# A change to a kernel

A Trainium2 kernel in raw Bass. Each change is traced through the code before it is run; then its result is given, and at the end why.

## The inputs

From the reference program:

~~~python
D_MODEL = 1024
BATCH = 1
SEQ = 256
DEPTH = 2
N_A_LAYERS = DEPTH // 2
N_B_LAYERS = DEPTH - N_A_LAYERS
PLE_DIM = 256
D_FF = 2816
EPS = 1e-6
N_SUBNORMS = 8
MLSTM_HEADS = 4
MLSTM_DV = D_MODEL // MLSTM_HEADS
MLSTM_DK = MLSTM_DV // 2
MLSTM_CHUNK = 128
MLSTM_QK_W = MLSTM_HEADS * MLSTM_DK
MLSTM_IN = 2 * MLSTM_QK_W + 2 * D_MODEL + 2 * MLSTM_HEADS
DIFF_HEAD_DIM = 64
DIFF_HEADS = D_MODEL // (2 * DIFF_HEAD_DIM)
Q_BLOCK = 128
DEPTH_2 = 1
N_HEADS = 16
HEAD_DIM = 64
ATTN_WIDTH = N_HEADS * HEAD_DIM
MOBA_BLOCK = 256
MOBA_TOPK = 3
MOBA_QBLOCK = 32
SSD_EXPAND = 2
SSD_INNER = SSD_EXPAND * D_MODEL
SSD_HEAD_DIM = 64
SSD_HEADS = SSD_INNER // SSD_HEAD_DIM
SSD_GROUPS = 8
SSD_STATE = 128
SSD_CONV = 4
SSD_CHUNK = 256
SSD_GN = SSD_GROUPS * SSD_STATE
SSD_CONV_CH = SSD_INNER + 2 * SSD_GN
PEER_HEADS = 8
PEER_NKEYS = 128
PEER_EXPERTS = PEER_NKEYS * PEER_NKEYS
PEER_QDIM = 256
PEER_TOPK = 16
PEER_TBLOCK = 128
N_BRANCH = 2
DEPTH_3 = 1
CHUNK = 64
D_RNN = 1280
def setup_inputs(seed=0):
    out = dict(first_inputs(seed))
    for name, value in second_inputs(seed + 1).items():
        if name != "x":
            out[name + "_2"] = value
    for name, value in third_inputs(seed + 2).items():
        if name != "x":
            out[name + "_3"] = value
    return out
def setup_inputs(seed=0):
    import zlib
    import numpy as np
    out = dict(_drawn_inputs(seed))
    spreads = {}
    factors = {'norm1_g_2': 6.719,
     'q_norm_g_2': 8.0,
     'k_norm_g_2': 8.0,
     'conv_b_2': 7.612,
     'd_skip_2': 28.792,
     'ssd_norm_g_2': 8.0,
     'norm2_g_2': 8.0,
     'w_peer_q_2': 3.027,
     'peer_keys1_2': 3.084,
     'peer_keys2_2': 3.102,
     'peer_u_2': 3.336,
     'peer_v_2': 3.048,
     'mix_norm_post_3': 16.594,
     'conv_a_b_3': 4.171,
     'b_rg_a_3': 64.0,
     'b_rg_x_3': 64.0,
     'b_merge_3': 64.0,
     'ffn_norm_post_3': 17.246,
     'conv_f_b_3': 26.649,
     'mix_norm_pre_3': 3.971,
     'ffn_norm_pre_3': 3.968}
    for name, (base, spread) in spreads.items():
        noise = np.random.default_rng([zlib.crc32(name.encode()), seed]).standard_normal(out[name].shape)
        drawn = base * np.exp(spread * noise) if base else spread * noise
        out[name] = jnp.asarray(drawn.astype(out[name].dtype))
    for name, factor in factors.items():
        out[name] = (out[name] * factor).astype(out[name].dtype)
    return out
~~~

## The kernel

This version passes the check below. Parts that the changes do not touch are left out, as marked.

~~~python
import math
from contextlib import ExitStack
import numpy as np
import concourse.bass as bass
from concourse import mybir
F32 = mybir.dt.float32
F32R = mybir.dt.float32r
BF16 = mybir.dt.bfloat16
U32 = mybir.dt.uint32
ALU = mybir.AluOpType
ACT = mybir.ActivationFunctionType
AX = mybir.AxisListType
# ... lines 13 to 17 left out
SELECTED = 72
# ... lines 19 to 23 left out
COLS = [
# ... lines 25 to 27 left out
    ("aw", 40, 128), ("ab", 10, 128), ("ra", 10, 128), ("rx", 10, 128),
# ... lines 29 to 40 left out
    def mark(self, name=None):
        self.n += self.step
        if name is not None:
            if name in self.fresh:
                raise ValueError(f"{self.sem.name}: {name} twice")
            self.fresh.add(name)
            self.at[name] = self.n
        return self.sem, self.step
    def need(self, name):
        return self.sem, self.at[name] if self.known else self.at.get(name, 0)
# ... lines 51 to 64 left out
    def of(self, name):
        return self.where[name][0]
    def done(self, name):
        return self.emptied[self.where[name][0]], 1
    def gone(self, name):
        b, turn = self.where[name]
        return self.emptied[b], turn
# ... lines 72 to 74 left out
    def wait_ge(self, sem, value):
        if value > self.seen.get(sem.name, 0):
            self.h.wait_ge(sem, value)
            self.seen[sem.name] = value
# ... lines 79 to 192 left out
    at["pr.u"] = len(out)
    for n in range(0, 128, 2):
        out.append(((8, 256), d["uT"][n // 2], [(128, g * 128, 256, 8, 128) for g in range(2)]))
    at["down pr"] = len(out)
    down(d["peer_v_2"][0], 128)
    w = d["w_in_3"][0]
    features(w, 1280, 4)
    features(w, 0, 10)
    features(w, 1792, 6)
    small(d["w_fo"], 0, 1, 96)
    features(w, 2560, 8)
    features(w, 3584, 8)
    tokens(w, 4608, 1024)
    tokens(w, 5648, 1024)
    tokens(d["w_proj_a_3"][0], 0, 1024, KT=10)
    tokens(w, 6672, 1024)
    tokens(d["w_proj_b_3"][0], 0, 1024)
    at["down m3"] = len(out)
    down(d["w_out_3"][0], 8)
    gated(d["w_up_3"][0], 24, 3072)
    at["down f3"] = len(out)
    down(d["w_down_3"][0], 24)
    return out, at
def groups_of(n):
    def until(m):
        return min(max(m - FIRST_HOT, 0) * 64 // (LAST_HOT - FIRST_HOT), 64)
    return range(until(n), until(n + 1))
def hot_at(n):
# ... lines 221 to 226 stand in the diff
    "vec", "var", "row_sum", "xn_part", "x_sum", "x_var", "xn_low", "x_turned", "hid", "ffn_lo", "out_lo",
    "prob", "part", "chan",
    "act", "square", "x_square", "xn_high", "turn_hi", "hid_hi", "out_hi", "expd", "gated", "beside",
    "pow", "pool",
    "mm",
]
DMAS = ["ident_in", "cols_in", "const", "x_in0", "x_in1", "pin", "lam_in", "dist_in", "keys_in", "spilled", "refilled", "rg_in", "merge_in",
        "stored", "gb0", "gb1"]
class Program:
    def __init__(self, nc, d, out, mem, ctx, marks, known):
        self.nc, self.d, self.out = nc, d, out
        (self.raw, self.halves, self.AR, self.part_at, self.XX, self.XF, self.cols, self.ident,
         self.identb, self.sel, self.iota, self.mask, self.st, self.xsel, self.first, self.ps, self.spill) = mem
        self.X = (self.XX[:, 0], self.XX[:, 1])
        sem = lambda n: ctx.enter_context(nc.semaphore(n))
        self.s = {n: Signal(sem(n), marks.setdefault(n, {}), known) for n in SIGNALS}
        self.dma = {n: Signal(sem("dma_" + n), marks.setdefault(n, {}), known, 16) for n in DMAS}
        self.raw_in = [sem(f"raw{r}_in") for r in range(NRAW)]
        self.hi_made, self.lo_made, self.piece_read = sem("hi_made"), sem("lo_made"), sem("piece_read")
        self.lo_pool = sem("lo_pool")
        emptied = [sem(f"emptied{b}") for b in range(8)]
        self.main = Banks([0, 1, 2, 3], emptied)
        self.aux = Banks([4, 5, 6, 7], emptied)
        self.left, self.right = Banks([1, 2], emptied), Banks([3, 0], emptied)
        self.late = Banks([3, 0, 1, 2], emptied)
        self.left.turn = self.right.turn = self.late.turn = self.main.turn
        self.full, self.row_read = {}, {}
        self.chunks, self.chunk_at = weight_chunks(d)
# ... lines 255 to 268 left out
                aside[end + 4 + i] = at, first + 4 + i if key == "p0" else end - 1
            if key in FOLLOW:
                for i in range(4):
                    kept[end + i] = end + 3
            if key == "p1":
                for i, (at, m) in enumerate(((5120, -3), (11264, -3), (16384, 4), (18432, 5))):
                    aside[end + 4 + i] = at, first + m
                for i in range(8):
                    kept[end + i] = end + 7
        self.home, self.before_in_ring, last = [], [], {}
        for n in range(len(self.pieces)):
            if n in aside:
                self.home.append((aside[n][0], None))
                self.before_in_ring.append(aside[n][1])
                continue
            r = sum(h[1] is not None for h in self.home) % NPIECE
            self.home.append((None, r))
            self.before_in_ring.append(last.get(r))
            last[r] = n
        self.upto = []
        done = made = -1
        for n in range(len(self.pieces)):
            while done + 1 < min(len(self.pieces), n + AHEAD + 8):
                b = self.before_in_ring[done + 1]
                if b is not None and kept.get(b, b) >= n:
                    break
                done += 1
            made = min(done, n + AHEAD if made < 0 else made + (2 if n in down_of or made < n + AHEAD else 1))
# ... lines 297 to 303 stand in the diff
        for c in range(len(self.chunks)):
            free = [r for r in range(NRAW) if r < 2 or not u + SELECTED // 2 <= c < u + 66]
            r = min(free, key=lambda r: -1 if used[r] is None else used[r])
            count[r] += 1
            self.slot.append(r)
            self.loads.append(count[r])
            self.before.append(used[r])
            used[r] = c
        self.hot_after = max(c for c in range(u + SELECTED // 2) if self.slot[c] == 2)
        self.x = self.AR[:, XAT:XAT + 2048].rearrange("p (j n) -> p j n", j=2)
        self.XN = self.ar(30720, 2, 1024)
        self.half = self.st[:, 0:16]
        self.rows_of = {}
    def ar(self, off, *shape):
        n = int(np.prod(shape))
        v = self.AR[:, off:off + n]
        if len(shape) == 2:
            v = v.rearrange("p (a b) -> p a b", b=shape[1])
        if len(shape) == 3:
            v = v.rearrange("p (a b c) -> p a b c", b=shape[1], c=shape[2])
        return v
    def pair(self, off, n, lo=None):
        return tuple(self.part_at(o, n * 256)[:, :].rearrange("p (a b) -> p a b", b=256)
                     for o in (off, off + n * 256 if lo is None else lo))
    def col(self, name, i=0, w=1):
        o, _, p = COL[name]
        return self.cols[0:p, o + i:o + i + w]
    def piece(self, m):
        c, i = self.pieces[m]
        p, off, stride, a, b = self.chunks[c][2][i]
        r = self.slot[c]
        if stride == b:
            src = self.raw[0:p, r, off:off + a * b].rearrange("p (a b) -> p a b", b=b)
        else:
            src = self.raw[0:p, r, 0:a * stride].rearrange("p (a b) -> p a b", b=stride)[:, :, off:off + b]
        off, n = self.home[m]
        z = self.part_at(off, 2 * PIECE)[0:p, :].rearrange("p (h n) -> p h n", h=2) if n is None else self.halves[0:p, n]
        hi, lo = (z[:, q, 0:a * b].rearrange("p (a b) -> p a b", b=b) for q in range(2))
        return src, hi, lo
    def next_four(self, key):
        return self.first_after[key] + (9 if key in ("f01", "f11") else 3)
    def by_tokens(self, key, j):
        return self.ar(20480, 2, 512)[:, j, :] if key == "f10" else self.XN[:, j, 0:512]
    def wide_banks(self, f):
        return (self.main, self.aux)[f // 2 % 2]
    def tile_banks(self, key, a, f):
        return self.main if (key, a, f) == ("f10", "g", 2) else self.wide_banks(f)
    def gate_banks(self, c, j):
        return self.main if (c, j) == (0, 1) else self.aux
    def df_banks(self, stage, h):
        return self.aux if h < {"s": 6, "t": 4, "v": 3}[stage] else self.main
    def lo_of(self, n):
        if n in self.on_pool:
            return self.lo_pool, self.on_pool.index(n) + 1
        return self.lo_made, n + 1 - sum(m < n for m in self.on_pool)
    def chunk_halved(self, c):
# ... lines 360 to 365 stand in the diff
        return self.ps[:, b, :].rearrange("p (a c) -> p a c", c=256)[:, :, 0:128]
    def odd_heads(self, key, c):
        off = {"df": 24576, "m2": 17408, "m3": 10496}[key] + c * 256
        return self.ar(16448 if key == "m3" and c == 6 else off, 2, 256)
    def half_q(self, key, at, c, odd):
        return self.odd_heads(key, c - c % 2)[:, c % 2, :] if odd else self.ar(at + c * 256, 256)
    def gb(self, slot):
        return self.AR[:, 28672 + slot * 1024:28672 + (slot + 1) * 1024]
ROW_LOADS = ["f00", "ml", "f01", "p0", "f10", "df", "f11", "p1", "misc", "m3", "f3"]
ROW_NAME = {"f00": "g01", "ml": "g03", "f01": "g05", "p0": "g07", "f10": "g11", "df": "g13",
            "f11": "g15", "p1": "g17", "misc": "misc", "m3": "mpost", "f3": "fpost"}
PIECES_OUT = {"f00": 22, "ml": 8, "f01": 22, "p0": 8, "f10": 22, "df": 8, "f11": 22, "p1": 8, "m2": 8,
              "pr": 128, "m3": 8, "f3": 24}
LATE = {"f00": 6, "ml": 5, "f01": 5, "p0": 8, "f10": 5, "df": 5, "f11": 5, "p1": 8, "m2": 3, "pr": 4, "m3": 5, "f3": 3}
ASIDE = {"f00": (23552, 13312, 15360, 17408, 19456, 21504), "ml": (20608, 22656, 0, 4096, 6144),
         "f01": (14848, 16896, 18944, 20992, 23040), "p0": ((7168, -3), (9216, -3), 16384, 18432, 20480, 22528),
         "f10": (13312, 20480, 22528, 24576, 0), "df": (13312, 15360, 17408, 24576, 0),
         "f11": (14848, 16896, 18944, 20992, 23040), "p1": ((7168, -3), (9216, -3), 16384, 18432, 20480, 22528),
         "m2": (0, 12288, 23552),
         "pr": (0, 2048, 4096, 6144), "m3": (4096, 6144, 8192, 10240, 22656)}
FOLLOW = {"f00": (15360, 21504), "ml": (20608, 22656), "p0": (16384, 18432), "df": (15360, 17408), "m2": (0, 12288),
          "pr": (4096, 6144), "m3": (10240, 22656)}
FACTOR = {"f00": 0.5, "f01": 0.5, "f10": 0.5, "f11": 0.5}
def tensor_engine(k):
    nc, ps, X, d = k.nc, k.ps, k.X, k.d
    mm, transpose = nc.tensor.matmul, nc.tensor.transpose
    pe, main, aux, s = On(nc.tensor), k.main, k.aux, k.s
    ident, identb, wide_banks = k.ident, k.identb, k.wide_banks
# ... lines 394 to 404 left out
        k.full[name] = s["mm"].last()
# ... lines 406 to 420 left out
        def of(c, j=None, high=False):
            c0 = c - c % per
            if high:
                return [s["turn_hi"].need((key, j, c))]
            return [banks[i].gone((key, i, c0)) if c % per == per - 1 else s["x_turned"].need((key, i, c))
                    for i in ((0, 1) if j is None else (j,))]
# ... lines 427 to 440 left out
        def of(c):
            if c % 2 == 0:
                return [s["x_turned"].need((key, c))]
            return [(banks if c < 8 else aux).gone((key, c - c % 2))]
# ... lines 445 to 506 left out
    def rows_mm(bs, n, hi, lo, act, k0, a, width, first, last, ready, js=(0, 1), half=None, sides=None):
# ... lines 508 to 511 left out
        for q, (wv, xv) in enumerate(order):
            if wv is lo:
                pe.wait_ge(*k.lo_of(n))
            for t in range(a):
                for need in ready(k0 + t) if half is None else ready(k0 + t, half, xv is xh):
                    pe.wait_ge(*need)
                for j in js:
                    for h in range(width // 512) if sides is None else sides:
# ... lines 520 to 551 left out
    def down(key, KT, act, ready, ring=32, before=nothing):
        bs = [aux.take(pe, (key, "o", i)) for i in range(4)]
        kept = []
        def products(t, n, hi, lo, js=(0, 1), sides=None):
            tile, at = ((k.first[:, 0], k.first[:, 1]), 0) if key == "pr" and t == 0 else (act, t % ring)
            return rows_mm(bs, n, hi, lo, tile, at, 1, 1024, t == 0, t == KT - 1,
                           lambda _: ready(t), js, sides=sides)
# ... lines 559 to 563 left out
        for j in range(2):
            for sides in ((0, 1),) if (key, j) == ("df", 0) else ((0,), (1,)):
                for t in range(KT - LATE[key], KT):
                    if j == 0 and 0 in sides:
                        before(t)
                        kept.append((t, *weights()))
                    ins = products(*kept[t - KT + LATE[key]], (j,), sides)
                    if j and 1 in sides:
                        ins.then_inc(k.piece_read, 1)
                if j and 1 in sides:
                    k.full[key, "o", 1, 1] = k.piece_read, kept[-1][1] + 1
                else:
                    for h in sides[:1]:
                        filled((key, "o", j, h), ins)
                    for h in sides[1:]:
# ... lines 579 to 588 left out
    def wide(key, banks, ready):
        n, hi, lo = weights()
        o = ps[:, banks.take(pe, key), :]
        for q in range(8):
            for need in ready(q):
                pe.wait_ge(*need)
            if q == 7:
                pe.wait_ge(*k.lo_of(n))
                for p in range(8):
                    mm(o[:, 0:256], lo[:, p, :], X[0][:, p, :], start=False, stop=False)
            ins = mm(o.rearrange("p (h t) -> p h t", t=256), hi[:, q, :], k.XX[:, :, q, :], start=q == 0, stop=q == 7)
        ins.then_inc(k.piece_read, 1)
        k.full[key] = k.piece_read, n + 1
# ... lines 602 to 622 left out
    def gated(key, nf, ready, second=None, third=nothing):
# ... lines 624 to 627 left out
        for f in range(2 if second else 0, nf, 2):
            for a in "gu":
                if key != "f3":
                    for g in range(0 if six and (a, f) == ("g", 2) else 2):
                        wide((key, a, f + g), wide_banks(f), ready)
# ... lines 633 to 643 left out
    def hidden(key):
# ... lines 645 to 652 left out
    def ffn(key, prev, third=nothing):
# ... lines 654 to 662 left out
        down(key, 22, k.pair(0, 22), hidden(key))
# ... lines 664 to 672 left out
    def mlstm(prev):
        turn_half("ml.x", prev, 0)
        rx = turned_x("ml.x")
# ... lines 676 to 718 left out
        first = four("ml.q", X, rx, lambda: turn_half("ml.x", prev, 1))
        small("ml", 2, 4, rx)
        turn_back("ml.q", first, (("ml.q", 0), ("ml.q", 2)))
        features("ml.k", 4, X, rx)
        pe.begin(decays(), 2)
        tokens("ml.v", 1024, X, rx)
# ... lines 725 to 734 left out
        for i in range(8):
# ... lines 736 to 742 left out
            rows_mm(bs, n, hi, lo, X, k0, 2, 512, k0 == 0, k0 == 6, rx).then_inc(k.piece_read, 1)
# ... lines 744 to 752 left out
    def ple(key, prev, turn_next):
        tokens(key + ".e", 1024, k.pair(13824, 2), lambda c: [s["vec"].need(key + ".p")], KT=2)
        turn_half(key + ".x", prev, 0)
        rx = turned_x(key + ".x")
        kept = []
        for j in range(2):
            for c in range(2):
# ... lines 760 to 762 left out
                for i in range(4):
# ... lines 764 to 768 left out
                    ins = rows_mm((b, b), n, hi, lo, X, 2 * i, 2, 512, i == 0, i == 3, rx, (j,), j)
# ... lines 770 to 776 left out
    def turn_prob(name, D, need, banks=aux):
# ... lines 778 to 873 left out
    def mix2(prev):
        rx = turned_x("m2.x")
# ... lines 876 to 878 left out
        tokens_by_halves("m2.q", X, rx, lambda: turn_half("m2.x", prev, 1))
        tokens("m2.k", 1024, X, rx)
        tokens("m2.v", 1024, X, rx)
# ... lines 882 to 908 left out
        tokens("m2.z", 2048, X, rx)
        tokens("m2.ga", 1024, X, rx)
# ... lines 911 to 916 left out
        small("m2", 1, 96, rx)
# ... lines 918 to 937 left out
        for f in range(0, 32, 2):
            b = main.take(pe, ("m2.c", f))
            for g in range(2):
                n, hi, lo = weights()
                ins = tile_mms(ps[:, b, g * 256:g * 256 + 256], n, hi, lo, X, 0, 8, True, True, rx)
# ... lines 943 to 984 left out
        for i in range(8):
# ... lines 986 to 993 left out
            rows_mm(bs, n, hi, lo, X, k0, 2, 512, k0 == 0, k0 == 6, rx).then_inc(k.piece_read, 1)
# ... lines 995 to 1021 left out
    def peer(prev):
        turn_half("pr.x", prev, 0)
        rx = turned_x("pr.x")
        B0 = 88 * 256
        qT, k1, k2 = k.ar(B0, 16, 256), k.ar(B0 - 2048, 8, 128), k.ar(B0 - 1024, 8, 128)
        first = four("pr.q", X, rx, lambda: turn_half("pr.x", prev, 1))
        for f in range(4, 16):
            wide(("pr.q", f), main, rx)
            if f == 5:
                turn_back("pr.q", first, (("pr.q", 0), ("pr.q", 2)))
        pe.wait_ge(*k.dma["keys_in"].need(2))
        for j in range(2):
            for sd in range(2):
                for h0 in (0, 4):
                    b = main.take(pe, ("pr.s", j, sd, h0))
                    pe.wait_ge(*main.gone(("pr.q", 2)))
                    pe.wait_ge(*main.gone(("pr.q", 7 if h0 == 0 else 15)))
                    for h in range(h0, h0 + 4):
                        ins = mm(ps[:, b, (h - h0) * 128:(h - h0 + 1) * 128],
                                 qT[:, 2 * h + sd, j * 128:(j + 1) * 128], (k1, k2)[sd][:, h, :],
                                 start=True, stop=True)
                    filled(("pr.s", j, sd, h0), ins)
        sel = k.AR[:, B0 + 3072:B0 + 3840].rearrange("p (w j n) -> p w j n", w=3, n=128)
        OA, OB = k.hot()
        def selected():
            b0, b1 = aux.take(pe, ("pr", "sel", 0)), aux.take(pe, ("pr", "sel", 1))
            pe.wait_ge(*s["vec"].need("pr.sel"))
            for q in range(3):
                bb, oo = (b0, q * 256) if q < 2 else (b1, 0)
                for j in range(2):
                    ins = transpose(ps[:, bb, oo + j * 128:oo + j * 128 + 128], sel[:, q, j], ident[:])
            filled(("pr", "sel"), ins)
        def weigh(g):
            b = aux.take(pe, ("pr.w", g))
            pe.wait_ge(*s["prob"].need(("pr.hot", g)))
            pe.wait_ge(*s["pool"].need(("pr.hot", g)))
            pe.wait_ge(*s["act"].need(("pr.hot", g)))
            for q in range(4):
# ... lines 1060 to 1066 stand in the diff
            o = n % 2 * 256
            ins = tile_mms(ps[:, b, o:o + 256], m, hi, lo, X, 0, 8, True, True, rx)
            ins.then_inc(k.piece_read, 1)
            if n % 2:
                k.full["pr.u", n - 1] = k.piece_read, m + 1
            if n == SELECTED:
                selected()
            for g in groups_of(n):
                weigh(g)
        down("pr", 128, X, lambda t: [s["part"].need(("pr.v", t))], ring=8)
    def mix3(prev):
        turn_half("m3.x", prev, 0)
        rx = turned_x("m3.x")
        xc, wrg = k.ar(0, 10, 256), (k.ar(17536, 26, 128), k.ar(20864, 26, 128))
        first = four("m3.ga", X, rx, lambda: turn_half("m3.x", prev, 1))
        features("m3.xa", 10, X, rx, behind=lambda: turn_back("m3.ga", first, (("m3.ga", 0), ("m3.ga", 2))))
        features("m3.ga", 10, X, rx, start=4)
        small("m3", 1, 96, rx)
        pe.wait_ge(*k.dma["rg_in"].need(1))
        pe.wait_ge(*main.gone(("m3.xa", 8)))
        for f in range(0, 10, 2):
            for i in range(2):
                b = main.take(pe, ("m3.rg", f, i))
                for g in range(2):
                    band = [(n, c) for n, (o, c) in enumerate(BAND) if o == f + g]
                    for n, c in band:
                        ins = mm(ps[:, b, g * 256:g * 256 + 256], wrg[i][:, n, :], xc[:, c, :],
                                 start=n == band[0][0], stop=n == band[-1][0])
# ... lines 1095 to 1097 left out
        features("m3.q", 8, X, rx)
        features("m3.k", 8, X, rx)
        tokens("m3.v", 1024, X, rx)
# ... lines 1101 to 1115 left out
        tokens("m3.g0", 1024, X, rx)
        tokens("m3.pa", 1024, k.pair(4096, 10), lambda c: [s["out_lo"].need(("m3.ya", c - c % 5))], KT=10)
        tokens("m3.g1", 1024, X, rx)
# ... lines 1119 to 1141 left out
    def ffn3(prev):
        turn_half("f3.x", prev, 0)
        gated("f3", 24, turned_x("f3.x"), lambda: turn_half("f3.x", prev, 1))
        down("f3", 24, k.pair(0, 24), hidden("f3"))
# ... lines 1146 to 1195 left out
def gpsimd_engine(k):
    nc, d, dma, s = k.nc, k.d, k.dma, k.s
    gp = On(nc.gpsimd)
    load = nc.gpsimd.dma_start
    st, half = k.st, k.half
    def inverse_root(dst, src, need, name):
        gp.wait_ge(*need)
        nc.gpsimd.tensor_tensor(dst, src, half[:, 0:src.shape[1]], ALU.pow).then_inc(*s["pow"].mark(name))
    def lower(n):
        src, hi, lo = k.piece(n)
        gp.wait_ge(k.hi_made, n + 1)
        nc.gpsimd.tensor_tensor(lo, src, hi.bitcast(F32), ALU.subtract).then_inc(k.lo_pool, 1)
    def residual(key, row, more):
# ... lines 1209 to 1215 left out
        if key == "m3":
            lower(k.next_four(key) - 1)
# ... lines 1218 to 1220 left out
    def normed(prev):
        for j in range(2):
            gp.wait_ge(*s["xn_low"].need((prev, j)))
            gp.wait_ge(*s["xn_high"].need((prev, j)))
    for j in range(2):
        inverse_root(st[:, 28 + j:29 + j], st[:, 26 + j:27 + j], s["x_var"].need(("in", j)), ("in", j))
    lower(0)
# ... lines 1228 to 1236 left out
    residual("p0", True, True)
    residual("f10", True, True)
    normed("f10")
    load(k.ar(12288, 256), d["rpack"][ROWS.index("misc"), 0:256].partition_broadcast(128)) \
        .then_inc(*dma["lam_in"].mark("lam"))
    sm = k.ar(12544, 64)
    for h in range(8):
        inverse_root(sm[:, 32 + 2 * h:34 + 2 * h], sm[:, 8 + 2 * h:10 + 2 * h], s["var"].need(("df.h", h)),
                     ("df.h", h))
    residual("df", True, True)
    normed("df")
    load(k.ar(13312, 2, 256), d["pT"][1]).then_inc(*dma["pin"].mark(1))
    residual("f11", True, True)
    residual("p1", True, True)
    normed("p1")
    load(k.ar(10240, 384), d["kpack"][:, 512:896]).then_inc(*dma["dist_in"].mark("dist"))
    sm = k.ar(10624, 128)
    for i in range(2):
        for j in range(2):
            o = 32 * i + 16 * j
            inverse_root(sm[:, 64 + o:80 + o], sm[:, o:o + 16], s["var"].need(("m2.qk", i)), ("m2.qk", i, j))
    cc = k.ar(25088, 256)
    for g in range(8):
        n = 2 * g
        inverse_root(cc[:, 144 + n:146 + n], cc[:, 128 + n:130 + n], s["var"].need(("m2.g", g)), ("m2.g", g))
    residual("m2", False, True)
    normed("m2")
    load(k.spill, k.x).then_inc(*dma["spilled"].mark("x"))
# ... lines 1265 to 1272 stand in the diff
    for need in k.chunk_halved(k.hot_after):
        gp.wait_ge(*need)
    for g in range(64):
        if g >= 2:
            gp.wait_ge(*k.full["pr.w", g - 2])
        for q in (2, 3):
            nc.gpsimd.tensor_scalar(OA[:, g % 2, q, :], k.iota[:], ih1[:, 4 * g + q:4 * g + q + 1],
                                    gw[:, 4 * g + q:4 * g + q + 1], ALU.is_equal, ALU.mult)
        nc.gpsimd.tensor_scalar(OB[:, g % 2, 0, :], k.iota[:], ih2[:, 4 * g:4 * g + 1], None, ALU.is_equal) \
            .then_inc(*s["pool"].mark(("pr.hot", g)))
    gp.wait_ge(*k.full["pr", "k", 111])
    gp.wait_ge(*dma["spilled"].need("x"))
    load(k.x, k.spill).then_inc(*dma["refilled"].mark("x"))
    residual("pr", False, True)
    normed("pr")
    for i in range(2):
        load(k.ar((17536, 20864)[i], 26, 128), d["rg"][i]).then_inc(*dma["rg_in"].mark(i))
    gp.wait_ge(*k.full["m3.ga", 2])
    for i in range(2):
        load(k.XN[:, i], d["rpack"][ROWS.index(f"merge{i}"), :].partition_broadcast(128)) \
            .then_inc(*dma["merge_in"].mark(i))
    residual("m3", True, True)
    residual("f3", True, False)
def vector_engine(k):
    nc, ps, X, st, x, XN, d = k.nc, k.ps, k.X, k.st, k.x, k.XN, k.d
    v, main, aux, s, full = On(nc.vector), k.main, k.aux, k.s, k.full
    te = nc.vector
    step = s["vec"]
    v.made = 0
    col, half = k.col, k.half
    def low_to(m):
        while v.made <= min(m, len(k.pieces) - 1):
            if v.made not in k.on_pool:
# ... lines 1306 to 1331 left out
        def of(j, tiles=range(8)):
            ts = slice(j * 128, (j + 1) * 128)
            for c in tiles:
                c0 = c - c % per
                b = banks[j].of((key, j, c0))
                v.wait_ge(*s["turn_hi"].need((key, j, c0 + per - 1)))
                te.scalar_tensor_tensor(lo[:, c, ts], ps[:, b, (c - c0) * 128:(c - c0) * 128 + 128], g(c),
                                        hi[:, c, ts].bitcast(F32), ALU.mult, ALU.subtract) \
                    .then_inc(*(banks[j].done((key, j, c0)) if c == c0 + per - 1 else s["x_turned"].mark((key, j, c))))
        return of
    def residual(key, src, banks, row, factor, more, arrive, pre=nothing):
        sides = [(h, slice(h * 512, (h + 1) * 512)) for h in range(2)]
# ... lines 1344 to 1347 left out
        def weighted(j, h):
# ... lines 1349 to 1352 left out
            hs = sides[h][1]
# ... lines 1354 to 1360 left out
        def summed(j):
            v.wait_ge(*s["pow"].need((key, j)))
            for h, hs in sides:
                v.wait_ge(*(aux.gone((key, "o", 2 * j + h)) if banks else s["row_sum"].need((key, "r", j, h))))
                te.scalar_tensor_tensor(x[:, j, hs], XN[:, j, hs], st[:, 26 + j:27 + j], x[:, j, hs], ALU.mult, ALU.add) \
                    .then_inc(*s["x_sum"].mark((key, j, h)))
        def added(j):
            for h, hs in sides:
# ... lines 1369 to 1383 left out
        if not banks:
            n = k.next_four(key)
# ... lines 1386 to 1389 left out
            summed(0)
# ... lines 1391 to 1397 left out
            if key == "p0":
# ... lines 1399 to 1404 left out
                summed(1)
# ... lines 1406 to 1419 left out
            summed(1)
# ... lines 1421 to 1430 left out
        if row:
# ... lines 1432 to 1434 left out
            summed(0)
        else:
            added(0)
        if key == "df":
            low_to(k.next_four(key) - 1)
        if key == "m3":
            low_to(k.next_four(key))
# ... lines 1442 to 1448 left out
        if key in ("f01", "f11"):
            summed(1)
            low_to(k.next_four(key) - 4)
# ... lines 1452 to 1454 left out
            low_to(k.next_four(key) - 2)
            return
        low_to(k.next_four(key) if more else -1)
        if row:
            summed(1)
# ... lines 1460 to 1488 left out
    def down(key, KT, row, factor, more=True, each=None):
# ... lines 1490 to 1496 left out
        if key != "df":
            low_to(k.next_four(key) - 1 if key == "m3" else k.upto[v.cur - 1])
# ... lines 1499 to 1502 left out
    def hidden(key, nf, product, hT, hb, third=lambda: None, added=None):
# ... lines 1504 to 1526 left out
    def ffn(key, between=None, third=lambda: None):
# ... lines 1528 to 1550 left out
        hidden(key, 22, product, k.pair(0, 22), hb, third, added)
# ... lines 1552 to 2080 left out
    def peer(prev):
# ... lines 2082 to 2172 left out
                             bc(st[:, 80:96].unsqueeze(2), [128, 16, 16]), ALU.mult).then_inc(*step.mark("pr.sel"))
            yield 256
        seT = k.xsel[:]
        ih1, gw = seT[:, 0:256], seT[:, 512:768]
        OA, _ = k.hot()
        def selected():
            v.wait_ge(*full["pr", "sel"])
            te.tensor_copy(seT[:, 0:512], ps[:, aux.of(("pr", "sel", 0)), :]).then_inc(*aux.done(("pr", "sel", 0)))
            te.tensor_copy(seT[:, 512:768], ps[:, aux.of(("pr", "sel", 1)), 0:256]) \
                .then_inc(*aux.done(("pr", "sel", 1)))
            v.wait_ge(*aux.gone(("pr", "sel", 1)))
            for need in k.chunk_halved(k.hot_after):
                v.wait_ge(*need)
        def hot(g):
            if g >= 2:
                v.wait_ge(*full["pr.w", g - 2])
            for q in range(2):
                c = g * 4 + q
                ins = te.tensor_scalar(OA[:, g % 2, q, :], k.iota[:], ih1[:, c:c + 1], gw[:, c:c + 1],
                                       ALU.is_equal, ALU.mult)
            ins.then_inc(*s["prob"].mark(("pr.hot", g)))
        def taken(f):
            t = weighed_before(f) * 4
            if t:
                v.wait_ge(*s["act"].need(("pr.h", f)))
                v.wait_ge(*aux.gone(("pr.w", weighed_before(f) - 1)))
                te.tensor_tensor(act[:, f:f + 2, 0:t], act[:, f:f + 2, 0:t], two(main.of(("pr.u", f)))[:, :, 0:t],
                                 ALU.mult).then_inc(*main.done(("pr.u", f)))
# ... lines 2201 to 2207 stand in the diff
            te.tensor_copy(act[:, m:128, ts], w[:, m:128]).then_inc(*aux.done(("pr.w", g)))
        v.begin(shared(select(), 1750), 1)
        for n in range(128):
            if n == SELECTED:
                v.finish()
            weights()
            if n == SELECTED + 1:
                selected()
            for g in hot_at(n):
                hot(g)
            if n and n % 2 == 0:
                taken(n - 2)
            for g in groups_of(n - 1):
                weighed(g, n // 2 * 2)
        v.parts = 0
        def part(t):
            for q in range(v.parts, min(t + 4, 128)):
                v.wait_ge(*s["hid_hi"].need(("pr.v", q)))
                low_half(k.unit(q)[1], act[:, q, :], k.unit(q)[0]).then_inc(*s["part"].mark(("pr.v", q)))
                v.parts = q + 1
        part(-3)
        taken(126)
        down("pr", 128, False, 1.0, each=part)
    def mix3(prev):
        xc, rr, ii, ya = k.ar(0, 10, 256), k.ar(4096, 10, 256), k.ar(6656, 10, 256), k.ar(12288, 10, 256)
        lamt, tmp = k.ar(16384, 4, 10), k.ar(9216, 5, 256)
        lm = [lamt[:, i, :] for i in range(4)]
        v.wait_ge(*s["act"].need("m3.lam"))
        for i, _ in enumerate(log1p(lm[0], lm[1], lm[2])):
            if i == 2:
                low_to(k.next_four("pr") + 1)
# ... lines 2239 to 2263 left out
        te.tensor_scalar(cum, ps[0:96, main.of(("m3", "small")), 0:256], col("fo"), None, ALU.add) \
# ... lines 2265 to 2490 left out
def scalar_engine(k):
    nc, ps, X, st, x, XN, d = k.nc, k.ps, k.X, k.st, k.x, k.XN, k.d
    a, main, aux, s, full = On(nc.scalar), k.main, k.aux, k.s, k.full
# ... lines 2494 to 2496 left out
    def high_to(m):
        while a.made <= min(m, len(k.pieces) - 1):
# ... lines 2499 to 2504 left out
            act(hi, src, ACT.Copy).then_inc(k.hi_made, 1)
# ... lines 2506 to 2510 left out
    def turned(key, dst, g, n=8, banks=main, start=0):
        for c in range(start, n, 2):
# ... lines 2513 to 2515 left out
            for cc in range(2):
                ins = act(dst[0][:, c + cc, :], ps[:, b, cc * 256:cc * 256 + 256], ACT.Copy, scale=g(c + cc))
            ins.then_inc(*s["turn_hi"].mark((key, c)))
    def turned_x(key, dst, g, banks=(aux, aux), per=4):
        def of(j, parts=range(0, 8, per)):
            ts = slice(j * 128, (j + 1) * 128)
            for c0 in parts:
                b = banks[j].of((key, j, c0))
                a.wait_ge(*full[key, j, c0])
                for c in range(c0, c0 + per):
                    act(dst[0][:, c, ts], ps[:, b, (c - c0) * 128:(c - c0) * 128 + 128], ACT.Copy, scale=g(c)) \
                        .then_inc(*s["turn_hi"].mark((key, j, c)))
        return of
    def residual(key, src, banks, row, factor, more, arrive, pre=nothing, mid=nothing):
        sides = [(h, slice(h * 512, (h + 1) * 512)) for h in range(2)]
# ... lines 2531 to 2540 left out
        def x_square(j):
            for h, hs in sides if more else ():
# ... lines 2543 to 2547 left out
        def x_high(j):
            if more:
                a.wait_ge(*s["pow"].need((key, "x", j)))
                act(XN[:, j, 0:512], x[:, j, 0:512], ACT.Copy, scale=st[:, 28 + j:29 + j]) \
                    .then_inc(*s["xn_high"].mark((key, j)))
        if not banks:
            n = k.next_four(key)
# ... lines 2555 to 2578 left out
        if key == "df":
            high_to(k.next_four(key) - 1)
        if key == "m3":
            high_to(k.next_four(key))
        x_square(0)
        if key == "df":
            high_to(k.next_four(key))
# ... lines 2586 to 2588 left out
        if key in ("f01", "f11"):
            n = k.next_four(key)
# ... lines 2591 to 2600 left out
        high_to(k.next_four(key) if more else -1)
# ... lines 2602 to 2604 left out
    def split(key):
        a.wait_ge(*full[key, "t", 0])
        act(k.by_tokens(key, 0), ps[:, main.of((key, "t", 0)), :], ACT.Copy).then_inc(*main.done((key, "t", 0)))
# ... lines 2608 to 2626 left out
    def down(key, KT, row, factor, more=True, each=None, mid=nothing):
# ... lines 2628 to 2630 left out
        for t in range(0 if key == "df" else KT):
            if each:
                each(t)
            if key == "m3":
                high_to(min(k.upto[a.cur], k.next_four(key) - 1))
# ... lines 2636 to 2642 left out
    def out_of(key, dst, func=ACT.Copy, scale=1.0):
# ... lines 2644 to 2648 left out
    def halves_of(key, dst, odd):
        def evac(f):
            a.wait_ge(*full[key, f])
            b = main.of((key, f))
            act(dst[:, f:f + 2, :], two(b), ACT.Copy, scale=col("hf")).then_inc(*s["out_hi"].mark((key, f)))
            act(k.odd_heads(odd, f), two(b), ACT.Copy, scale=col("hf", 1)).then_inc(*main.done((key, f)))
        return evac
    def rows_of(key, dst):
        def evac(c, j):
            a.wait_ge(*full[key, c, j])
            act(dst[:, j, c:c + 512], ps[:, main.of((key, c, j)), :], ACT.Copy) \
                .then_inc(*main.done((key, c, j)))
        return evac
    def ffn(key, between=None, mid=nothing, third=lambda: None):
        sg, hb, hT = k.ar(11264, 2, 2, 256), k.ar(12288, 2, 2, 256), k.pair(0, 22)
        def high(f):
            a.wait_ge(*(s["hid"].need((key, f)) if in_two(f) else main.gone((key, "u", f))))
            act(hT[0][:, f:f + 2, :], hb[:, f // 2 % 2], ACT.Copy).then_inc(*s["hid_hi"].mark((key, f)))
        def in_two(f):
            return f > 0 or key == "f00"
        def beside(a_, f):
            for g in range(2 if in_two(f) else 0):
# ... lines 2671 to 2676 left out
                act((sg if a_ == "g" else hb)[:, f // 2 % 2, g, :], ps[:, k.tile_banks(key, a_, f).of(tile), 256:512], ACT.Copy) \
# ... lines 2678 to 2780 left out
    def ple_input(l):
        def high():
            a.wait_ge(*k.dma["pin"].need(l))
            act(k.pair(13824, 2)[0], k.ar(13312, 2, 256), ACT.Copy).then_inc(*s["out_hi"].mark(f"p{l}.p"))
# ... lines 2785 to 2815 left out
    def diff(prev):
# ... lines 2817 to 2845 left out
        def out_pair(c):
            oT, b = k.pair(4096, 8), main.of(("df.o", c))
            a.wait_ge(*full["df.o", c])
            for cc in range(2):
                ins = act(oT[0][:, c + cc, :], ps[:, b, cc * 256:cc * 256 + 256], ACT.Copy, scale=col("sub"))
# ... lines 2851 to 2876 left out
    def attend(key, src, E_, yT, release):
# ... lines 2878 to 2885 left out
        def out_tiles(c):
            a.wait_ge(*full[key, "y", c])
            act(yT[0][:, c:c + 2, :], two(aux.of((key, "y", c))), ACT.Copy).then_inc(*s["out_hi"].mark((key, c)))
# ... lines 2889 to 2892 left out
    def mix2(prev):
# ... lines 2894 to 2908 left out
        def attention():
            for _ in range(6 + 4):
                yield
            for c in (0, 2):
                a.wait_ge(*full["m2.qk", 1, c])
                act(kT[:, c:c + 2, :], two(aux.of(("m2.qk", 1, c))), ACT.Copy, scale=col("kn")) \
# ... lines 2915 to 2953 left out
        def rows_x(f):
            a.wait_ge(*full["m2.xs", f])
            act(xs[:, :, f * 128:(f + 2) * 128], ps[:, aux.of(("m2.xs", f)), :].rearrange("p (j c) -> p j c", c=256),
                ACT.Copy).then_inc(*aux.done(("m2.xs", f)))
# ... lines 2958 to 3007 left out
        for i in range(8):
# ... lines 3009 to 3013 left out
            if i % 4 == 3:
                c = i // 4 * 512
                for j in range(2):
                    a.wait_ge(*full["m2.gb", c, j])
                    act(gB[:, j, c:c + 512], ps[:, k.left.of(("m2.gb", c, j)), :], ACT.Copy) \
# ... lines 3019 to 3023 left out
        def mixed(c):
            for f in (c // 128, c // 128 + 2):
                a.wait_ge(*full["m2.o", f])
                act(mx[0][:, f:f + 2, :], two(k.late.of(("m2.o", f))), ACT.Copy).then_inc(*s["out_hi"].mark(("m2.o", f)))
# ... lines 3028 to 3032 left out
    def peer(prev):
        B0 = 88 * 256
        hidden, qT = k.ar(0, 128, 256), k.ar(B0, 16, 256)
        s_ = k.AR[:, B0 + 6144:B0 + 10240].rearrange("p (j s h k) -> p j s h k", s=2, h=8, k=128)
        for _ in range(4):
            weights()
        split("pr.q")
        for f in range(4, 16):
            weights()
            if f == 6:
                out_of("pr.q", qT)(0)
                out_of("pr.q", qT)(2)
            a.wait_ge(*full["pr.q", f])
            act(qT[:, f, :], ps[:, main.of(("pr.q", f)), 256:512], ACT.Copy).then_inc(*s["beside"].mark(("pr.q", f)))
        for j in range(2):
            for sd in range(2):
                for h0 in (0, 4):
                    b = main.of(("pr.s", j, sd, h0))
                    a.wait_ge(*full["pr.s", j, sd, h0])
                    act(s_[:, j, sd, h0:h0 + 4, :], ps[:, b, :].rearrange("p (h k) -> p h k", k=128), ACT.Copy) \
                        .then_inc(*main.done(("pr.s", j, sd, h0)))
        _, OB = k.hot()
        ih2 = k.xsel[:, 256:512]
        def hot(g):
            if g >= 2:
                a.wait_ge(*full["pr.w", g - 2])
            for q in range(1, 4):
                ins = act(OB[:, g % 2, q, :], k.iota[:], ACT.Abs, scale=-1.0, bias=ih2[:, 4 * g + q:4 * g + q + 1])
            ins.then_inc(*s["act"].mark())
            a.wait_ge(*s["act"].last())
# ... lines 3063 to 3068 stand in the diff
            if t:
                ins = act(p[:, :, 0:t], p[:, :, 0:t], ACT.Gelu)
            if t < 256:
                ins = act(hidden[:, f:f + 2, t:256], p[:, :, t:256], ACT.Gelu)
            ins.then_inc(*(s["act"].mark(("pr.h", f)) if t else main.done(("pr.u", f))))
        for n in range(128):
            if n == FIRST_HOT - 1:
                a.wait_ge(*aux.gone(("pr", "sel", 1)))
                for need in k.chunk_halved(k.hot_after):
                    a.wait_ge(*need)
                hot(0)
            weights()
            if n == SELECTED - 2:
                w = k.AR[:, B0 + 1536:B0 + 1792]
                a.wait_ge(*s["vec"].need(("pr.sv", 1)))
                act(w, w, ACT.Exp).then_inc(*s["act"].mark("pr.exp"))
            for g in groups_of(n):
                if g:
# ... lines 3087 to 3093 stand in the diff
        def part(t):
            for q in range(a.parts, min(t + 4, 128)):
                if q:
                    a.wait_ge(*full["pr.u", 126])
                if q > 8:
                    a.wait_ge(*full["pr", "k", q - 8])
                if q >= 124:
                    a.wait_ge(*main.gone(("pr.u", q - q % 2)))
                act(k.unit(q)[0], hidden[:, q, :], ACT.Copy).then_inc(*s["hid_hi"].mark(("pr.v", q)))
                a.parts = q + 1
        part(-3)
        taken(126)
        down("pr", 128, False, 1.0, each=part)
    def mix3(prev):
        xc, rr, ii, ya = k.ar(0, 10, 256), k.ar(4096, 10, 256), k.ar(6656, 10, 256), k.ar(12288, 10, 256)
        lamt = k.ar(16384, 4, 10)
        lm = [lamt[:, i, :] for i in range(4)]
        exp_neg_abs(lm[0], col("lam", 0, 10), "m3.lam")
        def conv(f0):
            b = main.of(("m3.xa", f0))
            a.wait_ge(*full["m3.xa", f0])
            for q in range(2):
                f = f0 + q
                act(xc[:, f, :], ps[:, b, q * 256:q * 256 + 256], ACT.Identity,
                    scale=col("aw", 3 * 10 + f), bias=col("ab", f)).then_inc(*s["turn_hi"].mark(("m3.xa", f)))
        for _ in range(4):
            weights()
        split("m3.ga")
# ... lines 3122 to 3134 left out
        for f in range(0, 10, 2):
            for i in range(2):
                b = main.of(("m3.rg", f, i))
                a.wait_ge(*full["m3.rg", f, i])
                for g in range(2):
                    ins = act((rr, ii)[i][:, f + g, :], ps[:, b, g * 256:g * 256 + 256], ACT.Sigmoid,
                              bias=col(("ra", "rx")[i], f + g))
# ... lines 3142 to 3146 left out
        def lru():
# ... lines 3148 to 3174 left out
            for f in range(0, 10, 5):
                a.wait_ge(*s["part"].need(("m3.ya", f)))
                act(flat(yh[:, f:f + 5]), flat(ya[:, f:f + 5]), ACT.Copy).then_inc(*s["out_hi"].mark(("m3.ya", f)))
# ... lines 3178 to 3192 left out
        def mixed(c):
            for f in (c // 128, c // 128 + 2):
                a.wait_ge(*full["m3.o", f])
                act(mx[0][:, f:f + 2, :], two(main.of(("m3.o", f))), ACT.Copy).then_inc(*s["out_hi"].mark(("m3.o", f)))
# ... lines 3197 to 3211 left out
    def ffn3(prev):
# ... lines 3213 to 3230 left out
        def high(f):
            a.wait_ge(*s["part"].need(("f3.h", f)))
            act(hT[0][:, f:f + 2, :], hb[:, f // 2 % 2], ACT.Copy).then_inc(*s["hid_hi"].mark(("f3", f)))
# ... lines 3234 to 3257 left out
    act(XN[:, 0, 512:1024], x[:, 0, 512:1024], ACT.Copy, scale=st[:, 28:29]).then_inc(*s["xn_high"].mark(("in", 0)))
# ... lines 3259 to 3320 left out
    AR = sb("AR", [128, 32768])
# ... lines 3322 to 3337 left out
            ctx.enter_context(nc.psum_tensor("ps", [128, 8, 512], F32)),
# ... lines 3339 to 3360 left out
def kernel(**inputs):
# ... lines 3362 to 3366 left out
    parts = {
# ... lines 3368 to 3374 left out
        "ra": tiles(z["b_rg_a_3"]), "rx": tiles(z["b_rg_x_3"]),
# ... lines 3376 to 3381 left out
    for n, (o, w, p) in COL.items():
        cpack[:p, o:o + w] = parts[n]
# ... lines 3384 to 3399 left out
    full = np.zeros((2, 1280, 1280), np.float32)
# ... lines 3401 to 3415 left out
~~~

## The check

Each version is built for the chip and then run in the instruction-level simulator with its race detector on. The run must end, and the outputs must be finite and agree with the reference within bounds. A version can fail by a data race, a semaphore race, a deadlock, NaN or inf, wrong values, a read of memory that it has not written, or a refusal by the build. The simulator fills memory that was never written with NaN and refuses most reads of bytes that still belong to an earlier tile. The race detector takes semaphore waits and drains, with what follows from them, as order. Queue order serves between TensorE's matmuls and transposes, except in the row-tile case below; on another engine it does not order a compute instruction's write after an earlier compute instruction's read, whatever the distance. It also counts as data races, when nothing orders them, two engines on one PSUM bank and 32-partition quadrant, reads included; two matmuls from different row tiles of one tiling mode into one bank and quadrant; and two Pool instructions in which different Q7 cores both read or both write the same 16 partitions, the cores being counted from each operand's start partition. A wait on an engine's compute instruction covers its earlier compute instructions. Most reads of SBUF or PSUM bytes last written under another tensor's name are refused, padding included.

## Change 1, to the kernel above

~~~diff
--- before.py
+++ after.py
@@ -221,6 +221,8 @@
     return (0,) if n == FIRST_HOT - 1 else [g for g in groups_of(n) if g]
 def weighed_before(f):
     return groups_of(f).stop
+def low_on_pool(n):
+    return n % 2 == 1 or n % 12 == 6
 BAND = [(o, i) for o in range(10) for i in range(10)
         if 128 * i < 80 * ((128 * o + 127) // 80 + 1) and 128 * i + 128 > 80 * (128 * o // 80)]
 SIGNALS = [
@@ -297,7 +299,7 @@
             self.upto.append(made)
         u = self.chunk_at["pr.u"]
         self.u_first = self.last_piece[u - 1]
-        self.on_pool = [0] + [self.u_first + n for n in range(1, SELECTED, 2)] + [self.next_four("m3") - 1]
+        self.on_pool = [0] + [self.u_first + n for n in range(SELECTED) if low_on_pool(n)] + [self.next_four("m3") - 1]
         self.slot, self.loads, self.before = [], [], []
         used = {r: None for r in range(NRAW)}
         count = {r: 0 for r in range(NRAW)}
@@ -360,6 +362,8 @@
         return [self.lo_of(n) for n in range(self.last_piece[c] - 1, self.last_piece[c] - len(self.chunks[c][2]) - 1, -1)]
     def unit(self, q):
         return (self.first[:, 0, 0], self.first[:, 1, 0]) if q == 0 else (self.X[0][:, q % 8, :], self.X[1][:, q % 8, :])
+    def sides(self, n):
+        return self.ar((SELECTED + n % 8 * 2) * 256, 512)
     def hot(self):
         return (self.raw[:, 2, o:o + 1024].rearrange("p (o q i) -> p o q i", q=4, i=128) for o in (0, 1024))
     def diagonal(self, b):
@@ -1060,7 +1064,9 @@
                 ins = mm(ps[:, b, q * 128:(q + 1) * 128], OB[:, g % 2, q, :], OA[:, g % 2, q, :],
                          start=True, stop=True)
             filled(("pr.w", g), ins)
-        for n in range(128):
+        for n in range(SELECTED):
+            wide(("pr.u", n), main, rx)
+        for n in range(SELECTED, 128):
             if n % 2 == 0:
                 b = main.take(pe, ("pr.u", n))
             m, hi, lo = weights()
@@ -1265,8 +1271,17 @@
     B0 = 88 * 256
     for j in range(2):
         load(k.ar(B0 - 2048 + 1024 * j, 8, 128), d["keys"][j]).then_inc(*dma["keys_in"].mark(j + 1))
-    for n in range(1, SELECTED, 2):
-        lower(k.u_first + n)
+    act = k.ar(0, 128, 256)
+    def summed(f):
+        gp.wait_ge(*k.main.gone(("pr.u", f)))
+        gp.wait_ge(*k.main.gone(("pr.u", f + 1)))
+        parts = [k.ar((SELECTED + f % 8 * 2) * 256, 2, 2, 256)[:, :, h] for h in range(2)]
+        nc.gpsimd.tensor_tensor(act[:, f:f + 2, :], *parts, ALU.add).then_inc(*s["pool"].mark(("pr.u", f)))
+    for n in range(SELECTED + 4):
+        if n < SELECTED and low_on_pool(n):
+            lower(k.u_first + n)
+        if n % 2 and n >= 5:
+            summed(n - 5)
     OA, OB = k.hot()
     ih1, ih2, gw = k.xsel[:, 0:256], k.xsel[:, 256:512], k.xsel[:, 512:768]
     gp.wait_ge(*k.aux.gone(("pr", "sel", 1)))
@@ -2201,7 +2216,7 @@
         def weighed(g, m):
             v.wait_ge(*full["pr.w", g])
             if not weighed_before(m - 2):
-                v.wait_ge(*main.gone(("pr.u", m - 2)))
+                v.wait_ge(*(main.gone(("pr.u", m - 2)) if m - 2 >= SELECTED else s["act"].need(("pr.h", m - 2))))
             w = ps[:, aux.of(("pr.w", g)), :].rearrange("p (t i) -> p i t", i=128)
             ts = slice(g * 4, g * 4 + 4)
             te.tensor_tensor(act[:, 0:m, ts], act[:, 0:m, ts], w[:, 0:m], ALU.mult)
@@ -3063,6 +3078,10 @@
             act(OB[:, g % 2, 1:4, :], OB[:, g % 2, 1:4, :], ACT.Relu, scale=-1.0, bias=1.0) \
                 .then_inc(*s["act"].mark(("pr.hot", g)))
         def taken(f):
+            if f < SELECTED:
+                a.wait_ge(*s["pool"].need(("pr.u", f)))
+                act(hidden[:, f:f + 2, :], hidden[:, f:f + 2, :], ACT.Gelu).then_inc(*s["act"].mark(("pr.h", f)))
+                return
             t = weighed_before(f) * 4
             p = two(main.of(("pr.u", f)))
             a.wait_ge(*full["pr.u", f])
@@ -3087,7 +3106,14 @@
                     hot(g)
             if n == 1:
                 a.wait_ge(*full["pr.s", 1, 1, 4])
-            if n % 2 and n < 127:
+            if 1 <= n <= SELECTED:
+                a.wait_ge(*full["pr.u", n - 1])
+                act(k.sides(n - 1), ps[:, main.of(("pr.u", n - 1)), :], ACT.Copy).then_inc(*main.done(("pr.u", n - 1)))
+            if n % 2 == 0 and 4 <= n <= SELECTED:
+                taken(n - 4)
+            if n == SELECTED + 1:
+                taken(SELECTED - 2)
+            if n % 2 and SELECTED < n < 127:
                 taken(n - 1)
         a.wait_ge(*aux.gone(("pr.w", 63)))
         a.parts = 0
~~~

### Trace

1. Hunks in order.
- `low_on_pool(n)`: odd n, plus n % 12 == 6.
- `on_pool` gains u pieces 6, 18, 30, 42, 54, 66, moving their low halves from Vector to Pool.
- `sides(n)`: AR columns (72 + n%8*2)*256, 512 wide, so 18432 to 22528.
- Tensor: for n < 72 `wide` gives each u tile a whole main bank.
- Pool: `lower` is interleaved with `summed(f)`, which adds two halves from `sides` into `act[:, f:f+2]` and marks pool ("pr.u", f).
- Vector `weighed`: the wait becomes act ("pr.h", m-2) when m-2 < 72.
- Scalar `taken(f)`: for f < 72 an in-place Gelu after the pool mark.
- Scalar loop: copies bank to `sides`, `taken` lags by 4.

2. Piece bookkeeping. `lo_of` uses `on_pool.index(n) + 1`, which needs Pool to lower in list order. The list is 0, then u pieces ascending, then the m3 piece; the Pool code runs `lower(0)`, the ascending loop, then `residual("m3")`. The first u entries are 1, 3, 5, 6, 7, and the loop uses the same predicate. Vector tests `if v.made not in k.on_pool`, and its count subtracts `sum(m < n for m in self.on_pool)`. Both sides agree.

3. Does `wide` compute the same product? It writes hi·(Xhi | Xlo) over 512 columns, with lo·Xhi added into columns 0:256. The start is at q == 0 over the whole bank; the lo matmuls come before the stop at q == 7. The sum of the two halves is therefore hi·Xhi + lo·Xhi + hi·Xlo. One fp32 bank holds 512 columns, which the PSUM page of the Trainium skill gives as the limit. The only clear is the first matmul's, with no other group in that bank.

4. Layout of the sum. For f = 6, `parts` starts at (72+12)*256 = 21504 with shape 2, 2, 256; index `[:, :, h]` takes 21504 and 22016 for h = 0. `sides(6)` is 21504 to 22016 and `sides(7)` 22016 to 22528, each hi half first. So the two operands are the two halves of tiles 6 and 7. Output and inputs are [128, 2, 256] in SBUF, so Pool touches no PSUM. All operands start at partition 0.

5. Do the slots 4 to 7 overwrite the peer keys at 20480 to 22528? They do land there. The key readers are the `pr.s` matmuls. Scalar evacuates all eight `pr.s` banks before its loop, each after `a.wait_ge(*full["pr.s", j, sd, h0])`. The copies begin at n = 1, so those reads have ended, and the key DMA ended before them through `pe.wait_ge(*k.dma["keys_in"].need(2))`. That closes the key overlap. Older m2 readers of 18432 onward lie before the PE work that `full["pr.u", 0]` covers, through x turned and normed. Nothing printed puts `select()` storage below B0 = 22528: `sel`, the Exp slice and `s_` are all above it. The bulk of `select()` is left out and cannot be checked.

6. Slot reuse. Scalar at trip n copies tile n-1. The old occupant is n-9, whose pair base is at most n-9. First reuse: n = 9 copies tile 8 into slot 0; `taken(4)` ran at n = 8 and waited pool ("pr.u", 4), which covers `summed(0)`. At n = 10, tile 9 into slot 1, same wait. At n = 41, tile 40, `taken(36)` ran at 40, while tile 32 is needed. Last, n = 72, tile 71: `taken(66)` ran at 70, while 62 is needed. Reads and writes are ordered by semaphore.

7. Handover at 72. At n = 73 Scalar first runs `taken(SELECTED - 2)`, f = 70, waiting pool ("pr.u", 70), then `taken(72)`, which writes hidden units 72 and 73, the old slot 0. The pool wait covers every earlier Pool read, including `summed(64)`. The Scalar write of slot 0 at n = 65 preceded a Pool wait on it, so that overwrite is ordered too. Gelu calls are f = 0, 4-trip lag, at n = 4, 6, ..., 72 giving 0 to 68, then 70. None is missed or doubled; marks are unique.

8. Deadlock question. Scalar at even n waits for `summed(n-4)`, which Pool issues in its trip n+1, after `lower(u_first + n + 1)`. That needs the high half of piece n+1, so `weights()` at trip n must have made at least one piece ahead. AHEAD is left out; `upto` starts from `n + AHEAD` and moves on by at least one per piece, subject to the ring. The ring frees on earlier `piece_read`. PE tile n-1 needs bank of tile n-5, emptied at Scalar trip n-4, and its low half: Pool trip n-1 calls `lower` before `summed(n-6)`, and trips before it wait at most for tile n-6. That closes, given one piece of lookahead. First trips: Pool trip 5 does `lower(5)`, then waits tiles 0 and 1, copied at Scalar trips 1 and 2; Scalar waits at trip 4 only.

9. Pool tail. `range(SELECTED + 4)` reaches 75, so `summed(70)` is issued; its tiles 70 and 71 are copied at Scalar trips 71 and 72, ahead of the wait at 73. The hot loop follows on Pool and does not gate them.

10. Bank counts. Takes were 64; now 72 + 28 = 100. Both are 0 modulo 4, so later banks keep their rotation. Each early tile has one `main.done` from the Scalar copy; Vector's `taken` does nothing there while `t` is 0. That needs `weighed_before(f)` to be 0 below 72. FIRST_HOT is left out, but Scalar's `hot(0)` at FIRST_HOT - 1 waits for the selection that PE issues at 72 and Vector evacuates at 73, so groups start later.

11. Vector's reads. `weighed` multiplies `act[:, 0:m]`. With m-2 at 72 or above it waits `main.gone`, a Scalar increment after all early Gelus; when `weighed_before` is nonzero, Vector's `taken` has waited on act ("pr.h"). The final `part` follows `aux.gone(("pr.w", 63))`. No stale read remains.

12. Pool's write of `act[0:2]`. It waits on `main.gone(("pr.u", 0))`, which follows PE's earlier work, so aside pieces once kept at column 0 have been read. The Gelu waits for the Pool mark, a completion.

13. Weighing. No printed line yields a fault. The riskiest new access is `sides` over the keys and over Pool's unread sums; the `pr.s` waits and `a.wait_ge(*s["pool"].need(("pr.u", f)))` close it. Remaining doubt lies in the left-out `select()` storage, where a race would come first, and in AHEAD. The forecast is a pass.

Verdict before the run: it passes the check (chance of passing: 77 in 100).

### Result

The version passed the check. It also gave the right result on a Trainium2 chip.

## Why change 1 passed

A near version failed with a data race:

~~~text
RaceCondition: Single-core race (core 0)
READ(AR) without proper synchronization with prior op WRITE(AR) which is Activation instruction #1576, but this READ is only synchronized with Activation instructions through #1575.
Prior Instruction I-28215 : ACT Activation wait:S[pool]>=36 out=[dt.float32@AR_set+17920:[[32768, 128], [1, 512]]] in=[dt.float32@AR_set+17920:[[32768, 128], [1, 512]], 0, 1, 0] func=ActivationFunctionType.Gelu  update:S[act]++1
[cut]
~~~

From that version to this one:

~~~diff
--- before.py
+++ after.py
@@ -3110,6 +3110,8 @@
                 a.wait_ge(*full["pr.u", n - 1])
                 act(k.sides(n - 1), ps[:, main.of(("pr.u", n - 1)), :], ACT.Copy).then_inc(*main.done(("pr.u", n - 1)))
-            if n % 2 == 0 and 4 <= n <= SELECTED + 2:
+            if n % 2 == 0 and 4 <= n <= SELECTED:
                 taken(n - 4)
+            if n == SELECTED + 1:
+                taken(SELECTED - 2)
             if n % 2 and SELECTED < n < 127:
                 taken(n - 1)
~~~

The place that the near version broke is the handover at tile 72, where Scalar changes from the lagged Gelus to the direct ones. Vector's `weighed` reads `act[:, 0:m, ts]`. From m = 74 it waits on `full["pr.w", g]` and, while `weighed_before(m - 2)` is 0, on `main.gone(("pr.u", m - 2))`; later Vector's own `taken` has waited on act ("pr.h", m - 2). None of these waits names pair 70.

At m = 74 the wait on pair 72 suffices only because Scalar runs `taken(SELECTED - 2)` at n = 73 just before `taken(72)`. A wait on an engine's compute instruction covers its earlier compute instructions, as the stated check rule has it, so a wait on pair 72 covers pair 70.

The near version kept `4 <= n <= SELECTED + 2`, which put `taken(70)` at n = 74, after `taken(72)` at n = 73. Its message fits: AR column 17920 is 70 × 256, and `S[pool]>=36` is the thirty-sixth pair, f = 70. That Gelu is Activation #1576, while the read is synchronized only through #1575, the Scalar instruction before it: the Gelu of pair 72, or a high-half copy that `weights()` makes at n = 74. The message does not name the reader; likely it is Vector's product in `weighed` with m = 74. The added `if n == SELECTED + 1:` restores the order. The version passed the simulator and gave the right result on a chip; no chip run of the near version is shown.

The trace in hindsight. The forecast was right. Step 11 decided it: `main.gone` is "a Scalar increment after all early Gelus". That holds by step 7's order, `taken(SELECTED - 2)` before `taken(72)`. Step 13 ranked `sides` as riskiest, while the near version broke at this handover.

Step 8's "Scalar waits at trip 4 only" holds only of the wait for `summed(0)`: Scalar waits on `full["pr.u", n - 1]` from trip 1, and on the Pool mark at every even trip from 4 to 72, then at 73. The deadlock argument does not depend on it.

Steps 5, 8 and 10 rested on left-out `select()` storage, AHEAD and FIRST_HOT. The pass settles that none of them breaks this version in the simulator.

To carry over. When a change delays one engine's writes and hands over to an undelayed loop, check that the last delayed write is issued before the first undelayed instruction whose increment a reader takes as covering everything earlier.
